# A change to a kernel

A Trainium2 kernel in raw Bass. Each change is traced through the code before it is run; then its result is given, and at the end why.

## The inputs

From the reference program:

~~~python
D_MODEL = 1024
BATCH = 1
SEQ = 1024
DEPTH = 1
CHUNK = 128
A_WIDTH = D_MODEL
A_GROUPS = 8
A_GROUP_DIM = A_WIDTH // A_GROUPS
N_HEADS = 16
HEAD_DIM = 64
B_WIDTH = N_HEADS * HEAD_DIM
DILATED_PATTERNS = ((128, 1), (512, 4), (2048, 16))
BLOCK = 128
N_BRANCHES = 2
EPS = 1e-6
NEG_INF = -1e30
IN_COLS = 3 * A_WIDTH + 4 * B_WIDTH + N_BRANCHES * D_MODEL
DEPTH_2 = 2
N_A = DEPTH_2 // 2
N_B = DEPTH_2 - N_A
EXPAND = 2
D_INNER = EXPAND * D_MODEL
SSM_HEAD_DIM = 64
SSM_HEADS = D_INNER // SSM_HEAD_DIM
N_GROUPS = 4
HEADS_PER_GROUP = SSM_HEADS // N_GROUPS
D_STATE = 128
CONV_K = 4
CONV_DIM = D_INNER + 2 * N_GROUPS * D_STATE
IN_PROJ_DIM = 2 * D_INNER + 2 * N_GROUPS * D_STATE + SSM_HEADS
DT_MIN = 0.001
DT_MAX = 0.1
SB_HEAD_DIM = 64
SB_HEADS = D_MODEL // SB_HEAD_DIM
SB_WIDTH = SB_HEADS * SB_HEAD_DIM
SB_BLOCK = 128
PLE_DIM = 256
NORM_EPS = 1e-6
_drawn_inputs = setup_inputs
def setup_inputs(seed=0):
    out = dict(first_inputs(seed))
    for name, value in second_inputs(seed + 1).items():
        if name != "x":
            out[name + "_2"] = value
    return out
def setup_inputs(seed=0):
    import zlib
    import numpy as np
    out = dict(_drawn_inputs(seed))
    spreads = {}
    factors = {'g_v': 6.271,
     'm_conv_b_2': 5.911,
     'kv_norm_2': 4.08,
     'k_norm_2': 8.0,
     's_norm_2': 4.242,
     'q_norm_2': 8.0,
     'ple_norm_2': 5.928}
    for name, (base, spread) in spreads.items():
        noise = np.random.default_rng([zlib.crc32(name.encode()), seed]).standard_normal(out[name].shape)
        drawn = base * np.exp(spread * noise) if base else spread * noise
        out[name] = __import__('jax').numpy.asarray(drawn.astype(out[name].dtype))
    for name, factor in factors.items():
        out[name] = (out[name] * factor).astype(out[name].dtype)
    return out
~~~

## The kernel

This version passes the check below. Parts that the changes do not touch are left out, as marked.

~~~python
from contextlib import ExitStack
import numpy as np
import concourse.bass as bass
from concourse import mybir
F32 = mybir.dt.float32
F32R = mybir.dt.float32r
ALU = mybir.AluOpType
ACT = mybir.ActivationFunctionType
P = 128
S = 1024
DM = 1024
KT = DM // P
# ... lines 13 to 16 left out
HD = 64
# ... lines 18 to 38 left out
class Kernel:
    def __init__(self, nc, ctx, io):
        self.nc, self.io = nc, io
        self.taken = []
        def sb(name, shape, dt=F32):
            return ctx.enter_context(nc.sbuf_tensor(name, shape, dt))
# ... lines 45 to 51 left out
        self.acc = sb("acc", [P, S])
# ... lines 53 to 57 left out
        self.w_hi = ctx.enter_context(nc.semaphore("w_hi"))
        self.w_lo = ctx.enter_context(nc.semaphore("w_lo"))
    def semaphores(self, prefix):
        def sem(name):
            self.taken.append(self.nc.alloc_semaphore(prefix + name))
            return self.taken[-1]
# ... lines 64 to 73 left out
        n0, count = FIRST[stage], STAGES[stage]
# ... lines 75 to 82 left out
    def split_lo(self, dve, lap, s):
        dve.wait_ge(self.w_hi, 2 * lap + (s + 1))
        dve.tensor_tensor(self.wlo[:, s, :, :], self.wraw[:, s, :, :],
                          self.whi[:, s, :, :].bitcast(F32), ALU.subtract).then_inc(self.w_lo, 1)
# ... lines 87 to 161 left out
def stage_v(K, x_sb, xhi, xlo, vN):
    nc, n0 = K.nc, FIRST["v"]
    with ExitStack() as ctx:
        sem = K.semaphores("v_")
# ... lines 166 to 168 left out
        scaled = ctx.enter_context(nc.sbuf_tensor("v_scaled", [P, 2, S], F32))
# ... lines 170 to 288 left out
    nc, io, n0 = K.nc, K.io, FIRST["ug"]
    with ExitStack() as ctx:
        sem = K.semaphores("ug_")
# ... lines 292 to 296 left out
        u, gate = K.sq[:, 0, :], K.sq[:, 1, :]
# ... lines 298 to 389 left out
    nc, n0 = K.nc, FIRST["pa"]
    with ExitStack() as ctx:
        sem = K.semaphores("pa_")
        gate, merged = K.sq[:, 0, :], K.sq[:, 1, :]
# ... lines 394 to 454 left out
ROW_AT = [(0, 640, 1408, 2304)[r % 4] for r in range(16)]
ROW_COLS = 3328
def turns_of(slot):
    return [(u, g) for u in range(8) for g in range(U_GROUPS[u])
            if slot == 2 * u + 2 + int(g >= (U_GROUPS[u] + 1) // 2)]
def half_done_slot(c, half):
    return SLOT_OF[(2 * c + half) * KT + KT - 1]
def stage_attention(K, D, xhi, xlo, stack, out, y_first):
    nc, io = K.nc, K.io
    name = "att"
    n0 = FIRST[name]
    TK, TQ, TV, TG = range(4)
    with ExitStack() as ctx:
        sem = K.semaphores(name + "_")
        sb = lambda n, shape: ctx.enter_context(nc.sbuf_tensor(f"{name}_{n}", shape, F32))
# ... lines 470 to 474 left out
        gT, y_sb = sb("gT", [P, 2, S]), sb("y", [P, S])
        qT, kT = K.sq[:, 0, :], K.sq[:, 1, :]
# ... lines 477 to 481 left out
        k_low = ctx.enter_context(nc.sbuf_tensor("att_k_low", [P, 2, S], F32R))
        zeroed = sem("zeroed")
# ... lines 484 to 491 left out
        qk, biased, ex = sem("qk"), sem("biased"), sem("ex")
        turn, t_hi, t_lo, pv, ri, even = sem("turn"), sem("t_hi"), sem("t_lo"), sem("pv"), sem("ri"), sem("even")
        reduce_go = sem("reduce_go")
        y_part, y_add, y_out, silu = sem("y_part"), sem("y_add"), sem("y_out"), sem("silu")
        q_hi, q_lo, k_hi, k_lo, stacked = sem("q_hi"), sem("q_lo"), sem("k_hi"), sem("k_lo"), sem("stacked")
# ... lines 497 to 499 left out
        with nc.Block() as block:
            @block.sync
            def _(sp):
# ... lines 503 to 518 left out
                sp.wait_ge(qk, 16 * (PAIRS - 1))
# ... lines 520 to 523 left out
            def _(pool):
                def stack_parts(P_, q):
                    pool.wait_ge(k_hi, P_ + 1)
                    pool.sem_inc(dma_go, 1)
# ... lines 528 to 533 stand in the diff
                    pool.dma_start(out[p, :, :], y_sb[:, :]).then_inc(y_left, 16)
                    pool.wait_ge(y_left, 16 * p + 16)
# ... lines 536 to 548 stand in the diff
            def _(pe):
                def units(p, a, b):
                    for u in range(a, b):
                        c, half, k = u // (2 * KT), (u // KT) % 2, u % KT
                        if half == 0 and k == 0:
                            pe.wait_ge(K.w_lo, 4 * p + (n0 + c + 1))
                        if k == 0:
                            pe.wait_ge(evac, 8 * p + (2 * c + half + 1))
                        last = K.products(pe, D[:, half * H:half * H + H], c % 2, k, k, xhi, xlo, half,
                                          k == 0, k == KT - 1)
                        if k == KT - 1:
                            last.then_inc(dn, 1)
                def turn_v(p, g):
# ... lines 562 to 564 left out
                    for c in range(4):
                        col = (4 * g + c) * P
                        last = pe.transpose(pV[:, c * P:c * P + P], vT[:, col:col + P], K.ident[:, :])
                    last.then_inc(v_turn, 1)
# ... lines 569 to 576 stand in the diff
                        c1 = min(c0 + H, (i + 1) * P)
                        pe.matmul(scores[:, c0:c1], stack[:, q, h, i * P:i * P + P], stack[:, q, 2 + h, c0:c1],
                                  start=True, stop=False)
                        last = pe.matmul(scores[:, c0:c1], stack[:, q, h, i * P:i * P + P],
                                         k_low[:, h, c0:c1], start=False, stop=True)
                    last.then_inc(qk, 1)
                def turn_weights(p, u, g):
# ... lines 584 to 586 left out
                    col = 0
                    for b in (2 * g, 2 * g + 1):
                        for r in (2 * u, 2 * u + 1):
                            if b <= ROWS[r][1]:
                                at = ROW_AT[r] + b * P
# ... lines 592 to 594 left out
                def values(p, q, u, g):
                    h, j, n = u // 4, u % 4, U_BEFORE[u] + g
                    if u == 0:
                        pe.wait_ge(v_lo, 2 * p + 2)
                    pe.wait_ge(t_lo, G_PAIR * p + (n + 3))
                    if g == 0:
                        pe.wait_ge(y_add, 8 * p + (u + 1))
                    for b in (2 * g, 2 * g + 1):
                        v = v1[:, q, b, :] if h else v0[:, b, :]
                        lone = b == 2 * j + 1
                        c0 = P if lone else 0
                        at = 2 * P * (b - 2 * g)
                        pe.matmul(pO[:, c0:2 * P], v, w_high[:, n % 2, at:at + 2 * P - c0], start=b == 0, stop=False)
                        last = pe.matmul(pO[:, c0:2 * P], v, w_low[:, n % 2, at:at + 2 * P - c0],
                                         start=False, stop=lone)
                    last.then_inc(pv, 1)
                def pair(p, q, more):
                    u = 0
                    for slot in range(19):
# ... lines 614 to 623 stand in the diff
                            turn_v(p + 1, slot - 17)
                pe.sem_inc(pv, 2)
                pe.sem_inc(turn, 4)
                for c in range(4):
                    units(0, 16 * c, 16 * c + 16)
                for g in range(2):
                    turn_v(0, g)
                pe.wait_ge(zeroed, 1)
# ... lines 632 to 637 left out
            def _(act):
                def split(p, c):
                    if not (isinstance(p, int) and p == 0 and c < 2):
                        act.wait_ge(dn, 8 * p + (2 * c - 2))
                    K.split_hi(act, 2 * p + (n0 // 2 + c // 2), c % 2)
                def high_v(p, q, g):
# ... lines 644 to 648 left out
                    act.activation(v1[:, q, 4 * g:4 * g + 4, HD:P], v[:, :, HD:P], ACT.Copy).then_inc(v_hi, 1)
                def gate(p, q):
                    act.wait_ge(evac, 8 * p + 10)
                    act.activation(gT[:, q, :], gT[:, q, :], ACT.Silu).then_inc(silu, 1)
                def high(p, q, c):
                    act.wait_ge(evac, 8 * p + (2 * c + 4))
                    src, at, done = (qT, 0, q_hi) if c == TQ else (kT, 2, k_hi)
                    for h in range(2):
                        rows_h = slice(HD * h, HD * h + HD)
                        last = act.activation(stack[rows_h, q, at + h, :], src[rows_h, :], ACT.Copy)
                    last.then_inc(done, 1)
# ... lines 660 to 672 left out
                def part_y(p, u):
                    h = u // 4
                    act.wait_ge(pv, G_PAIR * p + (U_BEFORE[u + 1] + 2))
                    act.wait_ge(y_add, 8 * p + (u + 1))
                    act.activation(part[HD * h:HD * h + HD, :], pO[HD - HD * h:P - HD * h, 0:2 * P],
# ... lines 678 to 696 stand in the diff
                                split(p + 1, 3)
                            for c in (TK, TQ):
                                if slot == half_done_slot(c, 1) + 1:
                                    high(p + 1, 1 - q, c)
                        if more and slot == half_done_slot(2, 1) + 1:
# ... lines 702 to 717 left out
                pair(6, 0, True)
# ... lines 719 to 729 stand in the diff
                    if c == TQ:
                        dve.scalar_tensor_tensor(dst, D[:, cols], HD ** -0.5, K.R[:, cols],
# ... lines 732 to 748 stand in the diff
                    dve.wait_ge(qk, 16 * p + (r + 1))
# ... lines 750 to 763 left out
                def low_v(p, q, g):
# ... lines 765 to 768 left out
                    dve.tensor_tensor(v1[:, q, 4 * g:4 * g + 4, 0:HD], v[:, :, HD:P],
                                      v1[:, q, 4 * g:4 * g + 4, HD:P].bitcast(F32), ALU.subtract).then_inc(v_lo, 1)
                def low_weights(p, u, g):
# ... lines 772 to 774 left out
                    dve.tensor_tensor(w_low[:, n % 2, 0:cols], turned[n % 2][:, 0:cols],
                                      w_high[:, n % 2, 0:cols].bitcast(F32), ALU.subtract).then_inc(t_lo, 1)
                def add_y(p, u):
                    h, j = u // 4, u % 4
                    rows_h = slice(HD * h, HD * h + HD)
                    dve.wait_ge(y_part, 8 * p + (u + 1))
                    if u == 0:
# ... lines 782 to 795 stand in the diff
                            add_y(p, slot // 2 - 2)
                        for unit, g in turns_of(slot - 1):
                            low_weights(p, unit, g)
                        if slot < 16:
                            add_bias(p, slot)
                        if more:
                            for c in range(4):
# ... lines 803 to 827 stand in the diff
                dve.sem_inc(y_add, 1)
# ... lines 829 to 840 stand in the diff
                    for q in range(2):
# ... lines 842 to 844 left out
def stage_pb(K, D, xhi, xlo, y_dram, y, yhi, ylo, spill, merged):
    nc, n0 = K.nc, FIRST["pb"]
    with ExitStack() as ctx:
        sem = K.semaphores("pb_")
        D2 = ctx.enter_context(nc.psum_tensor("pb_D2", [P, S], F32))
        gate, part_a = K.sq[:, 0, :], K.sq[:, 1, :]
        y_hi, y_lo, y_land = sem("y_hi"), sem("y_lo"), [sem(f"y_land{k}") for k in range(KT // 2)]
        mm, g_scaled, g_sig, prod, m_done, a_land = sem("mm"), sem("gs"), sem("sig"), sem("prod"), sem("merged"), sem("a_land")
# ... lines 853 to 912 left out
def stage_residual(K, name, src, xhi, xlo, f_sb, x_dram, src_dram=None):
    nc, n0 = K.nc, FIRST[name]
    with ExitStack() as ctx:
        sem = K.semaphores(name + "_")
# ... lines 917 to 975 left out
GC = GH * SD
# ... lines 977 to 981 left out
def stage_dt(K, x_sb, f_sb, xhi, xlo, dt, dte, acum, e_acum, e_end, acum_dram):
    nc, io = K.nc, K.io
    with ExitStack() as ctx:
        sem = K.semaphores("dt_")
        sb = lambda n, shape, dt=F32: ctx.enter_context(nc.sbuf_tensor("dt_" + n, shape, dt))
# ... lines 987 to 1114 left out
def stage_ssm(K, xhi, xlo, f_sb, dt, dte, acum, e_acum, e_end, acum_dram):
    nc, io, n0 = K.nc, K.io, FIRST["ssm"]
    with ExitStack() as ctx:
        sem = K.semaphores("ssm_")
        sb = lambda n, shape, dt=F32: ctx.enter_context(nc.sbuf_tensor("ssm_" + n, shape, dt))
# ... lines 1120 to 1126 left out
        BC = sb("BC", [P, 2, S])
# ... lines 1128 to 1137 left out
        y_sb = sb("y_sb", [P, GC])
# ... lines 1139 to 1149 left out
        silu, yz, y_hi, y_lo = sem("silu"), sem("yz"), sem("y_hi"), sem("y_lo")
# ... lines 1151 to 1183 left out
                def units(g, c, a, b):
                    for q in range(a, b):
                        half, k = q // KT, q % KT
                        if q == 0:
                            pe.wait_ge(K.w_lo, GROUP_TILES * g + (n0 + c + 1))
                        if k == 0:
                            pe.wait_ge(evac, OUTS * g + (2 * c + half + 1))
                        last = K.products(pe, D[:, half * H:half * H + H], c % 2, k, k, xhi, xlo, half,
                                          k == 0, k == KT - 1)
                        if k == KT - 1:
                            last.then_inc(dn, 1)
# ... lines 1195 to 1273 left out
                def split(g, m, outs):
                    act.wait_ge(dn, OUTS * g + outs)
                    K.split_hi(act, 7 * g + (n0 // 2 + m // 2), m % 2)
# ... lines 1277 to 1338 left out
                def split(g, m):
                    K.split_lo(dve, 7 * g + (n0 // 2 + m // 2), m % 2)
# ... lines 1341 to 1485 left out
AUX_SLOT = dict(k_square=6, k_sum=7, k_turn0=8, k_turn1=9, k_back0=10, k_back1=11, v_turn0=12,
                v_turn1=13, k_parts=12, k_low=17, q_parts=16, q_square=16, q_sum=17)
def stage_stick(K, xhi, xlo, f_sb, f_dram, stack, out):
    nc, io = K.nc, K.io
    name = "stick"
    n0 = FIRST[name]
    TK, TV, TQ, TG = range(4)
    with ExitStack() as ctx:
        sem = K.semaphores(name + "_")
        sb = lambda n, shape: ctx.enter_context(nc.sbuf_tensor(f"{name}_{n}", shape, F32))
# ... lines 1496 to 1501 left out
        gT, y_sb = sb("gT", [P, 2, S]), sb("y", [P, S])
        qT = sb("qT", [P, S])
# ... lines 1504 to 1508 left out
        k_low = ctx.enter_context(nc.sbuf_tensor("stick_k_low", [P, 2, S], F32R))
        zeroed = sem("zeroed")
# ... lines 1511 to 1515 left out
        q_pos, q_neg = sb("q_pos", [P, 2, 16]), sb("q_neg", [P, 2, 16])
# ... lines 1517 to 1521 left out
        kT = K.sq[:, 0, :]
        kRaw, square, kN = K.sq[:, 0, :], K.sq[:, 1, :], K.sq[:, 1, :]
# ... lines 1524 to 1529 stand in the diff
        turn, t_hi, t_lo, pv = sem("turn"), sem("t_hi"), sem("t_lo"), sem("pv")
        y_part, y_add, y_out, silu, gated = sem("y_part"), sem("y_add"), sem("y_out"), sem("silu"), sem("gated")
# ... lines 1532 to 1534 left out
        q_hi, q_lo, k_hi, k_lo, stacked = sem("q_hi"), sem("q_lo"), sem("k_hi"), sem("k_lo"), sem("stacked")
        y_left, y_free, dma_go = sem("y_left"), sem("y_free"), sem("dma_go")
        with nc.Block() as block:
            @block.sync
            def _(sp):
# ... lines 1540 to 1552 left out
                sp.wait_ge(qk, 16 * (PAIRS - 1))
# ... lines 1554 to 1557 left out
            def _(pe):
                def units(p, a, b):
                    for u in range(a, b):
                        c, half, k = u // (2 * KT), (u // KT) % 2, u % KT
                        if half == 0 and k == 0:
                            pe.wait_ge(K.w_lo, 4 * p + (n0 + c + 1))
                        if k == 0:
                            pe.wait_ge(evac, 8 * p + (2 * c + half + 1))
                        if isinstance(p, int) and p == 0 and u < KT:
                            pe.wait_ge(x_lo, k + 1)
                        last = K.products(pe, D[:, half * H:half * H + H], c % 2, k, k, xhi, xlo, half,
                                          k == 0, k == KT - 1)
                        if k == KT - 1:
                            last.then_inc(dn, 1)
                def turn_v(p, g):
# ... lines 1573 to 1577 left out
                    for c in range(4):
                        col = (4 * g + c) * P
# ... lines 1580 to 1591 left out
                def turn_k(p, g):
# ... lines 1593 to 1596 left out
                    for c in range(4):
                        col = (4 * g + c) * P
                        last = pe.transpose(pV[:, c * P:c * P + P], kRaw[:, col:col + P], K.ident[:, :])
                    last.then_inc(k_turn, 1)
                def back_k(p, g):
# ... lines 1602 to 1604 left out
                    for c in range(4):
                        col = (4 * g + c) * P
                        last = pe.transpose(pV[:, c * P:c * P + P], kN[:, col:col + P], K.ident[:, :])
                    last.then_inc(k_back, 1)
# ... lines 1609 to 1616 stand in the diff
                        c1 = min(c0 + H, (i + 1) * P)
                        pe.matmul(scores[:, c0:c1], stack[:, q, h, i * P:i * P + P], stack[:, q, 2 + h, c0:c1],
                                  start=True, stop=False)
                        pe.matmul(scores[:, c0:c1], stack[:, q, h, i * P:i * P + P],
                                  k_low[:, h, c0:c1], start=False, stop=c1 <= i * P)
                    pe.matmul(scores[:, i * P:i * P + P], identr[:, :], maskr[:, :],
                              start=False, stop=True).then_inc(qk, 1)
                def turn_weights(p, u, g):
# ... lines 1625 to 1627 left out
                    col = 0
                    for b in (2 * g, 2 * g + 1):
                        for r in (2 * u, 2 * u + 1):
                            if b <= ROWS[r][1]:
                                at = ROW_AT[r] + b * P
# ... lines 1633 to 1635 left out
                def values(p, q, u, g):
                    h, j, n = u // 4, u % 4, U_BEFORE[u] + g
                    if u == 0:
                        pe.wait_ge(v_lo, 2 * p + 2)
                    pe.wait_ge(t_lo, G_PAIR * p + (n + 3))
                    if g == 0:
                        pe.wait_ge(y_add, 8 * p + (u + 1))
                    for b in (2 * g, 2 * g + 1):
                        v = v1[:, q, b, :] if h else v0[:, b, :]
                        lone = b == 2 * j + 1
                        c0 = P if lone else 0
                        at = 2 * P * (b - 2 * g)
                        pe.matmul(pO[:, c0:2 * P], v, w_high[:, n % 2, at:at + 2 * P - c0], start=b == 0, stop=False)
                        last = pe.matmul(pO[:, c0:2 * P], v, w_low[:, n % 2, at:at + 2 * P - c0],
                                         start=False, stop=lone)
                    last.then_inc(pv, 1)
# ... lines 1652 to 1659 left out
                def pair(p, q, more):
                    u = 0
# ... lines 1662 to 1672 stand in the diff
                            aux(p + 1, slot)
# ... lines 1674 to 1676 left out
                units(0, 0, KT)
# ... lines 1678 to 1682 left out
                pe.wait_ge(zeroed, 1)
# ... lines 1684 to 1689 left out
            def _(act):
                def split(p, c):
                    if not (isinstance(p, int) and p == 0 and c < 2):
                        act.wait_ge(dn, 8 * p + (2 * c - 2))
                    if not (isinstance(p, int) and p == PAIRS):
                        act.wait_ge(w_gain, 4 * p + (c + 1))
                    K.split_hi(act, 2 * p + (n0 // 2 + c // 2), c % 2)
                def high_v(p, q, g):
# ... lines 1698 to 1702 left out
                    act.activation(v1[:, q, 4 * g:4 * g + 4, HD:P], v[:, :, HD:P], ACT.Copy).then_inc(v_hi, 1)
                def square_of(p, q, which):
                    act.wait_ge(evac, 8 * p + (2 * (TQ if which else TK) + 4))
# ... lines 1706 to 1714 left out
                def store_k(p, q, g):
                    act.wait_ge(k_back, 2 * p + (g + 1))
                    act.activation(kT[:, g * H:g * H + H], pV[:, :], ACT.Copy,
                                   scale=gains[:, 0:1]).then_inc(k_done, 1)
# ... lines 1719 to 1722 left out
                def high(p, q, c):
                    if c == TQ:
                        act.wait_ge(evac, 8 * p + (2 * TQ + 4))
                    else:
                        act.wait_ge(k_done, 2 * p + 2)
                    src, at, done = (qT, 0, q_hi) if c == TQ else (kT, 2, k_hi)
                    for h in range(2):
                        rows_h = slice(HD * h, HD * h + HD)
                        last = act.activation(stack[rows_h, q, at + h, :], src[rows_h, :], ACT.Copy)
                    last.then_inc(done, 1)
# ... lines 1733 to 1737 left out
                def gate(p, q):
                    act.wait_ge(evac, 8 * p + 10)
                    act.wait_ge(v_turn, 2 * p + 2)
                    act.activation(K.acc[:, :], gT[:, q, :], ACT.Sigmoid).then_inc(silu, 1)
                def weights(p, q, r):
                    h, i = ROWS[r]
                    n = (i + 1) * P
                    act.wait_ge(qk, 16 * p + (r + 1))
# ... lines 1746 to 1748 left out
                    u = r // 2
# ... lines 1750 to 1756 stand in the diff
                    n = U_BEFORE[u] + g
                    cols = 3 * P if g == u % 4 else 4 * P
# ... lines 1759 to 1761 left out
                def part_y(p, u):
                    h = u // 4
                    act.wait_ge(pv, G_PAIR * p + (U_BEFORE[u + 1] + 2))
                    act.wait_ge(y_add, 8 * p + (u + 1))
                    act.activation(part[HD * h:HD * h + HD, :], pO[HD - HD * h:P - HD * h, 0:2 * P],
                                   ACT.Copy).then_inc(y_part, 1)
                def pair(p, q, more):
# ... lines 1769 to 1778 stand in the diff
                            gate(p, q)
                        if more:
                            if slot == 0:
                                split(p + 1, 1)
                            if slot == half_done_slot(0, 1) + 1:
# ... lines 1784 to 1790 left out
                act.sem_inc(sig, 1)
# ... lines 1792 to 1810 left out
            def _(dve):
                def split(p, c):
                    K.split_lo(dve, 2 * p + (n0 // 2 + c // 2), c % 2)
# ... lines 1814 to 1830 stand in the diff
                    dve.wait_ge(v_hi, 2 * p + (g + 1))
                    v = pV[:, :].rearrange("p (c d) -> p c d", d=P)
                    dve.tensor_tensor(v0[:, 4 * g:4 * g + 4, HD:P], v[:, :, 0:HD],
                                      v0[:, 4 * g:4 * g + 4, 0:HD].bitcast(F32), ALU.subtract)
                    dve.tensor_tensor(v1[:, q, 4 * g:4 * g + 4, 0:HD], v[:, :, HD:P],
                                      v1[:, q, 4 * g:4 * g + 4, HD:P].bitcast(F32), ALU.subtract).then_inc(v_lo, 1)
                def low_weights(p, u, g):
# ... lines 1838 to 1840 left out
                    dve.tensor_tensor(w_low[:, n % 2, 0:cols], turned[n % 2][:, 0:cols],
                                      w_high[:, n % 2, 0:cols].bitcast(F32), ALU.subtract).then_inc(t_lo, 1)
                def add_y(p, u):
                    h, j = u // 4, u % 4
                    rows_h = slice(HD * h, HD * h + HD)
                    dve.wait_ge(y_part, 8 * p + (u + 1))
                    if u == 0:
# ... lines 1848 to 1857 stand in the diff
                    dve.wait_ge(recip, 2 * p + 1)
                def norm_k(p, g):
                    dve.wait_ge(k_turn, 2 * p + (g + 1))
                    r = k_inv[:, 8 * g:8 * g + 8].unsqueeze(2).to_broadcast([P, 8, HD])
                    dve.tensor_tensor(kN[:, g * H:g * H + H].rearrange("p (a d) -> p a d", d=HD),
                                      pV[:, :].rearrange("p (a d) -> p a d", d=HD), r, ALU.mult).then_inc(kn_done, 1)
                def inverse_q(p, q):
                    dve.wait_ge(rooted, 2 * p + 2)
                    dve.reciprocal(q_inv[:, :], q_root[:, :]).then_inc(recip, 1)
# ... lines 1867 to 1890 stand in the diff
                        if slot == AUX_SLOT[f"k_turn{g}"]:
                            norm_k(p, g)
                    if slot == AUX_SLOT["q_sum"]:
                        inverse_q(p, q)
                def pair(p, q, more):
                    for slot in range(19):
                        if slot == 0 and not more:
# ... lines 1898 to 1900 left out
                        for unit, g in turns_of(slot - 1):
# ... lines 1902 to 1909 stand in the diff
                                    if half_done_slot(c, half) + 1 == slot:
                                        scale(p + 1, 1 - q, c, half)
# ... lines 1912 to 1917 left out
                        if more and slot == half_done_slot(2, 1) + 1:
                            split(p + 2, 0)
                        if more:
                            aux(p + 1, 1 - q, slot)
# ... lines 1922 to 1928 stand in the diff
                dve.tensor_copy(maskr[:, :], raw_mask).then_inc(masks, 1)
# ... lines 1930 to 1932 left out
                dve.sem_inc(y_add, 1)
# ... lines 1934 to 1955 left out
            def _(pool):
                def gain(p, c):
                    n = (p + (n0 // 4)) * 2 + c // 2
                    pool.wait_ge(K.w_land[c % 2], 16 * n + 16)
                    g = K.vec[:, VEC["kv_norm"]:VEC["kv_norm"] + KT] if c in (TK, TV) else \
                        K.vec[:, VEC["s_norm"]:VEC["s_norm"] + KT]
                    tile = K.wraw[:, c % 2, :, :]
                    pool.tensor_tensor(tile, tile, g.unsqueeze(2).to_broadcast([P, KT, P]), ALU.mult).then_inc(w_gain, 1)
# ... lines 1964 to 1969 stand in the diff
                                       keep[:, r % 2, S - n + 1:S + 1], ALU.mult).then_inc(ex, 1)
                def stack_parts(p, q):
                    pool.wait_ge(k_hi, p + 1)
                    pool.sem_inc(dma_go, 1)
# ... lines 1974 to 1979 stand in the diff
                    pool.dma_start(out[p, :, :], y_sb[:, :]).then_inc(y_left, 16)
                def pair(p, q, more, more2):
# ... lines 1982 to 1987 stand in the diff
                            pool.sem_inc(y_free, 1)
                        if more and slot in (1, 3):
                            gain(p + 1, 2 + slot // 2)
                        if more2 and slot in (8, 14):
# ... lines 1992 to 1997 stand in the diff
                for c in range(4):
                    gain(0, c)
                pool.memset(k_low[:, :, :].bitcast(F32), 0.0).then_inc(zeroed, 1)
# ... lines 2001 to 2006 stand in the diff
                    for q in range(2):
# ... lines 2008 to 2025 left out
def stage_ple(K, layer, xhi, xlo, f_sb, unused, squared, out=None):
    nc, io, name = K.nc, K.io, f"ple{layer}"
    n0 = FIRST[name]
    KP = 2
    with ExitStack() as ctx:
        sem = K.semaphores(name + "_")
        sb = lambda n, shape, dt=F32: ctx.enter_context(nc.sbuf_tensor(f"{name}_{n}", shape, dt))
# ... lines 2033 to 2037 left out
        w_hi, w_lo = sb("w_hi", [P, KT, KP, P], F32R), sb("w_lo", [P, KT, KP, P], F32R)
        gate = K.sq
# ... lines 2040 to 2042 left out
        mm, pm, scaled, sig, gated, added = sem("mm"), sem("pm"), sem("scaled"), sem("sig"), sem("gated"), sem("added")
# ... lines 2044 to 2148 left out
def bass_program(nc, io, out):
    with ExitStack() as ctx:
        K = Kernel(nc, ctx, io)
        def tensors(stack, *names, dt=F32):
            return [stack.enter_context(nc.sbuf_tensor(n, [P, KT, S], dt)) for n in names]
# ... lines 2154 to 2159 left out
        with ExitStack() as b1:
            with ExitStack() as shared:
                stack = shared.enter_context(nc.sbuf_tensor("stack", [P, 2, 4, S], F32R))
            f_sb, = tensors(b1, "f1")
            with ExitStack() as b2:
# ... lines 2165 to 2190 left out
                with nc.sbuf_tensor("ple_in", [P, 4, S], F32) as unused:
# ... lines 2192 to 2204 left out
    u, v, gate, q, k, val, b_gate, g_a, g_b = weight_tiles(a["w_in"][0]).reshape(9, 8, P, KT, P)
# ... lines 2206 to 2259 left out
~~~

## The check

Each version is built for the chip and then run in the instruction-level simulator with its race detector on. The run must end, and the outputs must be finite and agree with the reference within bounds. A version can fail by a data race, a semaphore race, a deadlock, NaN or inf, wrong values, a read of memory that it has not written, or a refusal by the build. The simulator fills memory that was never written with NaN and refuses most reads of bytes that still belong to an earlier tile. The race detector takes semaphore waits and drains, with what follows from them, as order. Queue order serves between TensorE's matmuls and transposes, except in the row-tile case below; on another engine it does not order a compute instruction's write after an earlier compute instruction's read, whatever the distance. It also counts as data races, when nothing orders them, two engines on one PSUM bank and 32-partition quadrant, reads included; two matmuls from different row tiles of one tiling mode into one bank and quadrant; and two Pool instructions in which different Q7 cores both read or both write the same 16 partitions, the cores being counted from each operand's start partition. A wait on an engine's compute instruction covers its earlier compute instructions. Most reads of SBUF or PSUM bytes last written under another tensor's name are refused, padding included.

## Change 1, to the kernel above

~~~diff
--- before.py
+++ after.py
@@ -528,6 +528,28 @@
                     for h in range(2):
                         pool.dma_start(stack[HD - HD * h:P - HD * h, q, 2 + h, :],
                                        stack[HD * h:HD * h + HD, q, 2 + h, :]).then_inc(stacked, 16)
+                def low_k(p, q):
+                    pool.wait_ge(k_hi, p + 1)
+                    if not (isinstance(p, int) and p == 0):
+                        pool.wait_ge(qk, 16 * p)
+                    for h in range(2):
+                        rows_h = slice(HD * h, HD * h + HD)
+                        pool.tensor_tensor(k_low[rows_h, h, :], kT[rows_h, :],
+                                           stack[rows_h, q, 2 + h, :].bitcast(F32), ALU.subtract).then_inc(k_lo, 1)
+                        pool.wait_ge(k_lo, 2 * p + (h + 1))
+                def output(p, q):
+                    pool.wait_ge(y_add, 8 * p + 9)
+                    pool.wait_ge(silu, p + 1)
+                    pool.tensor_tensor(y_sb[:, :], y_sb[:, :], gT[:, q, :], ALU.mult).then_inc(y_out, 1)
+                def split(p, c):
+                    K.split_lo(pool, 2 * p + (n0 // 2 + c // 2), c % 2)
+                def ahead(p, q):
+                    split(p, 1)
+                    split(p, 2)
+                    stack_parts(p, q)
+                    split(p, 3)
+                    split(p + 1, 0)
+                    low_k(p, q)
                 def store(p):
                     pool.wait_ge(y_out, p + 1)
                     pool.sem_inc(dma_go, 1)
@@ -536,13 +558,22 @@
                     pool.sem_inc(y_free, 1)
                 pool.sem_inc(y_free, 1)
                 pool.memset(k_low[:, :, :].bitcast(F32), 0.0).then_inc(zeroed, 1)
+                pool.wait_ge(zeroed, 1)
+                split(0, 2)
                 stack_parts(0, 0)
+                low_k(0, 0)
+                split(0, 3)
+                split(1, 0)
                 with pool.Fori(0, 3) as i:
                     for q in range(2):
-                        stack_parts(2 * i + (q + 1), 1 - q)
+                        ahead(2 * i + (q + 1), 1 - q)
+                        output(2 * i + q, q)
                         store(2 * i + q)
-                stack_parts(7, 1)
+                ahead(7, 1)
+                output(6, 0)
                 store(6)
+                split(8, 1)
+                output(7, 1)
                 store(7)
                 pool.wait_ge(y_left, 16 * PAIRS)
             @block.tensor
@@ -569,8 +600,8 @@
                 def score(p, q, r):
                     h, i = ROWS[r]
                     if r == 0:
-                        pe.wait_ge(k_lo, p + 1)
-                        pe.wait_ge(q_lo, p + 1)
+                        pe.wait_ge(k_lo, 2 * p + 2)
+                        pe.wait_ge(q_lo, 2 * p + 2)
                         pe.wait_ge(stacked, 32 * p + 32)
                     pe.wait_ge(biased, 16 * p + (r + 1))
                     for c0 in range(0, (i + 1) * P, H):
@@ -614,10 +645,10 @@
                         if slot < 16:
                             score(p, q, slot)
                         n_units = UNITS[slot] if more else int(slot < 2 * KT)
+                        units(p + 1, u, u + n_units)
+                        u += n_units
                         for unit, g in turns_of(slot - 1):
                             values(p, q, unit, g)
-                        units(p + 1, u, u + n_units)
-                        u += n_units
                         for unit, g in turns_of(slot):
                             turn_weights(p, unit, g)
                         if more and slot in (17, 18):
@@ -678,19 +709,17 @@
                                    ACT.Copy).then_inc(y_part, 1)
                 def pair(p, q, more):
                     for slot in range(19):
-                        if slot == 0 and not more:
-                            split(p + 1, 1)
+                        if slot in range(5, 19, 2):
+                            part_y(p, slot // 2 - 2)
                         for unit, g in turns_of(slot - 1):
                             high_weights(p, unit, g)
-                        if slot in range(5, 19, 2):
-                            part_y(p, slot // 2 - 2)
                         if slot < 16:
                             weights(p, slot)
                         if slot == 1:
+                            split(p + 1, 1)
+                        if slot == 17:
                             gate(p, q)
                         if more:
-                            if slot == 0:
-                                split(p + 1, 1)
                             if slot == half_done_slot(0, 1) + 1:
                                 split(p + 1, 2)
                             if slot == half_done_slot(1, 1) + 1:
@@ -719,11 +748,11 @@
                 pair(7, 1, False)
             @block.vector
             def _(dve):
-                def split(p, c):
-                    K.split_lo(dve, 2 * p + (n0 // 2 + c // 2), c % 2)
                 def scale(p, q, c, half):
                     cols = slice(half * H, half * H + H)
                     dve.wait_ge(dn, 8 * p + (2 * c + half + 1))
+                    if c == TK and not (isinstance(p, int) and p == 0):
+                        dve.wait_ge(k_lo, 2 * p)
                     if c == TV and not (isinstance(p, int) and p == 0):
                         dve.wait_ge(v_turn, 2 * p)
                     dst = {TV: vT[:, cols], TQ: qT[:, cols], TK: kT[:, cols], TG: gT[:, q, cols]}[c]
@@ -732,17 +761,11 @@
                                                  ALU.mult, ALU.mult).then_inc(evac, 1)
                     else:
                         dve.tensor_tensor(dst, D[:, cols], K.R[:, cols], ALU.mult).then_inc(evac, 1)
-                def low(p, q, c):
-                    src, at, hi_done, done = (qT, 0, q_hi, q_lo) if c == TQ else (kT, 2, k_hi, k_lo)
-                    dve.wait_ge(hi_done, p + 1)
-                    if c == TK:
-                        dve.wait_ge(zeroed, 1)
-                    for h in range(2):
-                        rows_h = slice(HD * h, HD * h + HD)
-                        dst = stack[HD - HD * h:P - HD * h, q, h, :] if c == TQ else k_low[rows_h, h, :]
-                        last = dve.tensor_tensor(dst, src[rows_h, :], stack[rows_h, q, at + h, :].bitcast(F32),
-                                                 ALU.subtract)
-                    last.then_inc(done, 1)
+                def low_q(p, q, h):
+                    dve.wait_ge(q_hi, p + 1)
+                    rows_h = slice(HD * h, HD * h + HD)
+                    dve.tensor_tensor(stack[HD - HD * h:P - HD * h, q, h, :], qT[rows_h, :],
+                                      stack[rows_h, q, h, :].bitcast(F32), ALU.subtract).then_inc(q_lo, 1)
                 def add_bias(p, r):
                     h, i = ROWS[r]
                     n = (i + 1) * P
@@ -782,14 +805,8 @@
                         dve.wait_ge(y_free, p + 1)
                     dve.tensor_tensor(y_sb[rows_h, 2 * P * j:2 * P * j + 2 * P], pO[rows_h, 0:2 * P],
                                       part[rows_h, :], ALU.add).then_inc(y_add, 1)
-                def output(p, q):
-                    dve.wait_ge(y_add, 8 * p + 9)
-                    dve.wait_ge(silu, p + 1)
-                    dve.tensor_tensor(y_sb[:, :], y_sb[:, :], gT[:, q, :], ALU.mult).then_inc(y_out, 1)
                 def pair(p, q, more):
                     for slot in range(19):
-                        if slot == 0 and not more:
-                            split(p + 1, 1)
                         if 1 <= slot <= 16:
                             normalise(p, slot - 1)
                         if slot in range(5, 19, 2):
@@ -803,25 +820,15 @@
                                 for half in range(2):
                                     if half_done_slot(c, half) + 1 == slot:
                                         scale(p + 1, 1 - q, c, half)
-                            if slot == half_done_slot(TQ, 1) + 2:
-                                low(p + 1, 1 - q, TQ)
-                            if slot == 17:
-                                low(p + 1, 1 - q, TK)
-                            if slot == 0:
-                                split(p + 1, 1)
-                            if slot == half_done_slot(0, 1) + 1:
-                                split(p + 1, 2)
-                            if slot == half_done_slot(1, 1) + 1:
-                                split(p + 1, 3)
-                        if more and slot == half_done_slot(2, 1) + 1:
-                            split(p + 2, 0)
+                            for h in range(2):
+                                if slot == half_done_slot(TQ, 1) + 2 + h:
+                                    low_q(p + 1, 1 - q, h)
                         if more and slot == 18:
                             low_v(p + 1, 1 - q, 0)
                     if more:
                         scale(p + 1, 1 - q, 3, 1)
                         low_v(p + 1, 1 - q, 1)
                     add_y(p, 7)
-                    output(p, q)
                 dve.sem_inc(evac, 2)
                 dve.sem_inc(biased, 1)
                 dve.sem_inc(t_lo, 2)
@@ -829,12 +836,9 @@
                 for c in range(4):
                     for half in range(2):
                         scale(0, 0, c, half)
-                    if c < 2:
-                        split(0, c + 2)
-                    if c in (TQ, TK):
-                        low(0, 0, c)
-                    if c == 2:
-                        split(1, 0)
+                    if c == TQ:
+                        for h in range(2):
+                            low_q(0, 0, h)
                 for g in range(2):
                     low_v(0, 0, g)
                 with dve.Fori(0, 3) as i:
@@ -1524,6 +1528,7 @@
         dn, evac = sem("dn"), sem("evac")
         v_turn, v_hi, v_lo = sem("v_turn"), sem("v_hi"), sem("v_lo")
         qk, sig, scan, ex = sem("qk"), sem("sig"), sem("scan"), sem("ex")
+        kept = sem("kept")
         squared, summed, rooted, k_ready, q_ready = sem("squared"), sem("summed"), sem("rooted"), sem("k_ready"), sem("q_ready")
         k_turn, kn_done, k_back, k_done = sem("k_turn"), sem("kn_done"), sem("k_back"), sem("k_done")
         landed, masks, w_gain, recip = sem("landed"), sem("masks"), sem("w_gain"), sem("recip")
@@ -1609,8 +1614,8 @@
                 def score(p, q, r):
                     h, i = ROWS[r]
                     if r == 0:
-                        pe.wait_ge(k_lo, p + 1)
-                        pe.wait_ge(q_lo, p + 1)
+                        pe.wait_ge(k_lo, 2 * p + 2)
+                        pe.wait_ge(q_lo, 2 * p + 2)
                         pe.wait_ge(stacked, 32 * p + 32)
                     pe.wait_ge(sig, 16 * p + (r + 1))
                     for c0 in range(0, (i + 1) * P, H):
@@ -1662,11 +1667,11 @@
                     for slot in range(19):
                         if slot < 16:
                             score(p, q, slot)
-                        for unit, g in turns_of(slot - 1):
-                            values(p, q, unit, g)
                         if more:
                             units(p + 1, u, u + UNITS[slot])
                             u += UNITS[slot]
+                        for unit, g in turns_of(slot - 1):
+                            values(p, q, unit, g)
                         for unit, g in turns_of(slot):
                             turn_weights(p, unit, g)
                         if more:
@@ -1750,7 +1755,7 @@
                     act.wait_ge(turn, G_PAIR * p + (U_BEFORE[u - 1] + 4 if u >= 1 else 1))
                     col = 2 * i + h
                     act.activation(keep[:, r % 2, S - n:S], scores[:, 0:n], ACT.Sigmoid,
-                                   scale=q_neg[:, q, col:col + 1])
+                                   scale=q_neg[:, q, col:col + 1]).then_inc(kept, 1)
                     act.activation(rows[:, ROW_AT[r]:ROW_AT[r] + n], scores[:, 0:n], ACT.Sigmoid,
                                    scale=q_pos[:, q, col:col + 1]).then_inc(sig, 1)
                 def high_weights(p, u, g):
@@ -1769,10 +1774,10 @@
                     for slot in range(19):
                         if slot == 0 and not more:
                             split(p + 1, 1)
+                        if slot in range(5, 19, 2):
+                            part_y(p, slot // 2 - 2)
                         for unit, g in turns_of(slot - 1):
                             high_weights(p, unit, g)
-                        if slot in range(5, 19, 2):
-                            part_y(p, slot // 2 - 2)
                         if slot < 16:
                             weights(p, q, slot)
                         if slot == 0:
@@ -1814,17 +1819,17 @@
                 def scale(p, q, c, half):
                     cols = slice(half * H, half * H + H)
                     dve.wait_ge(dn, 8 * p + (2 * c + half + 1))
+                    if c == TK and not (isinstance(p, int) and p == 0):
+                        dve.wait_ge(k_lo, 2 * p)
                     if c == TV and not (isinstance(p, int) and p == 0):
                         dve.wait_ge(v_turn, 2 * p)
+                        dve.wait_ge(gated, p)
                     dst = {TV: vT[:, cols], TQ: qT[:, cols], TK: kRaw[:, cols], TG: gT[:, q, cols]}[c]
                     dve.tensor_tensor(dst, D[:, cols], K.R[:, cols], ALU.mult).then_inc(evac, 1)
-                def gate(p, q):
-                    dve.wait_ge(silu, p + 1)
-                    dve.tensor_tensor(gT[:, q, :], gT[:, q, :], K.acc[:, :], ALU.mult).then_inc(gated, 1)
                 def products(p, r):
                     h, i = ROWS[r]
                     n = (i + 1) * P
-                    dve.wait_ge(sig, 16 * p + (r + 2))
+                    dve.wait_ge(kept, 16 * p + (r + 1))
                     k = keep[:, r % 2, S - n:S][:, ::-1]
                     dve.tensor_tensor_scan(k, k, k, 1.0, ALU.mult, ALU.bypass).then_inc(scan, 1)
                 def low_v(p, q, g):
@@ -1848,10 +1853,6 @@
                         dve.wait_ge(y_free, p + 1)
                     dve.tensor_tensor(y_sb[rows_h, 2 * P * j:2 * P * j + 2 * P], pO[rows_h, 0:2 * P],
                                       part[rows_h, :], ALU.add).then_inc(y_add, 1)
-                def output(p, q):
-                    dve.wait_ge(y_add, 8 * p + 9)
-                    dve.wait_ge(gated, p + 1)
-                    dve.tensor_tensor(y_sb[:, :], y_sb[:, :], gT[:, q, :], ALU.mult).then_inc(y_out, 1)
                 def inverse_k(p):
                     dve.wait_ge(rooted, 2 * p + 1)
                     dve.reciprocal(k_inv[:, :], k_root[:, :]).then_inc(recip, 1)
@@ -1867,24 +1868,17 @@
                     dve.wait_ge(recip, 2 * p + 2)
                     dve.tensor_scalar(q_pos[:, q, :], q_inv[:, :], HD ** -0.5, None, ALU.mult)
                     dve.tensor_scalar(q_neg[:, q, :], q_inv[:, :], -HD ** -0.5, None, ALU.mult).then_inc(q_ready, 1)
-                def low(p, q, c):
-                    src, at, hi_done, done = (qT, 0, q_hi, q_lo) if c == TQ else (kT, 2, k_hi, k_lo)
-                    dve.wait_ge(hi_done, p + 1)
-                    if c == TK:
-                        dve.wait_ge(zeroed, 1)
-                    for h in range(2):
-                        rows_h = slice(HD * h, HD * h + HD)
-                        dst = stack[HD - HD * h:P - HD * h, q, h, :] if c == TQ else k_low[rows_h, h, :]
-                        last = dve.tensor_tensor(dst, src[rows_h, :], stack[rows_h, q, at + h, :].bitcast(F32),
-                                                 ALU.subtract)
-                    last.then_inc(done, 1)
+                def low_q(p, q, h):
+                    dve.wait_ge(q_hi, p + 1)
+                    rows_h = slice(HD * h, HD * h + HD)
+                    dve.tensor_tensor(stack[HD - HD * h:P - HD * h, q, h, :], qT[rows_h, :],
+                                      stack[rows_h, q, h, :].bitcast(F32), ALU.subtract).then_inc(q_lo, 1)
                 def aux(p, q, slot):
                     if slot == AUX_SLOT["k_sum"]:
                         inverse_k(p)
-                    if slot == AUX_SLOT["k_low"]:
-                        low(p, q, TK)
-                    if slot == AUX_SLOT["q_parts"] + 1:
-                        low(p, q, TQ)
+                    for h in range(2):
+                        if slot == AUX_SLOT["q_parts"] + 1 + h:
+                            low_q(p, q, h)
                     for g in range(2):
                         if slot == AUX_SLOT[f"v_turn{g}"]:
                             low_v(p, q, g)
@@ -1902,8 +1896,6 @@
                             low_weights(p, unit, g)
                         if slot < 16:
                             products(p, slot)
-                        if slot == 1:
-                            gate(p, q)
                         if more:
                             for c in range(4):
                                 for half in range(2):
@@ -1922,7 +1914,6 @@
                     if more:
                         scale(p + 1, 1 - q, 3, 1)
                     add_y(p, 7)
-                    output(p, q)
                 dve.sem_inc(evac, 2)
                 dve.wait_ge(landed, 32)
                 dve.tensor_copy(identr[:, :], K.ident[:, :]).then_inc(masks, 1)
@@ -1964,6 +1955,7 @@
                 def weigh(p, r):
                     h, i = ROWS[r]
                     n = (i + 1) * P
+                    pool.wait_ge(sig, 16 * p + (r + 2))
                     pool.wait_ge(scan, 16 * p + (r + 1))
                     row = rows[:, ROW_AT[r]:ROW_AT[r] + n]
                     pool.tensor_tensor(row, row,
@@ -1974,6 +1966,22 @@
                     for h in range(2):
                         pool.dma_start(stack[HD - HD * h:P - HD * h, q, 2 + h, :],
                                        stack[HD * h:HD * h + HD, q, 2 + h, :]).then_inc(stacked, 16)
+                def low_k(p, q):
+                    pool.wait_ge(k_hi, p + 1)
+                    if not (isinstance(p, int) and p == 0):
+                        pool.wait_ge(qk, 16 * p)
+                    for h in range(2):
+                        rows_h = slice(HD * h, HD * h + HD)
+                        pool.tensor_tensor(k_low[rows_h, h, :], kT[rows_h, :],
+                                           stack[rows_h, q, 2 + h, :].bitcast(F32), ALU.subtract).then_inc(k_lo, 1)
+                        pool.wait_ge(k_lo, 2 * p + (h + 1))
+                def output(p, q):
+                    pool.wait_ge(y_add, 8 * p + 9)
+                    pool.wait_ge(gated, p + 1)
+                    pool.tensor_tensor(y_sb[:, :], y_sb[:, :], gT[:, q, :], ALU.mult).then_inc(y_out, 1)
+                def gate(p, q):
+                    pool.wait_ge(silu, p + 1)
+                    pool.tensor_tensor(gT[:, q, :], gT[:, q, :], K.acc[:, :], ALU.mult).then_inc(gated, 1)
                 def store(p):
                     pool.wait_ge(y_out, p + 1)
                     pool.sem_inc(dma_go, 1)
@@ -1982,6 +1990,10 @@
                     for slot in range(19):
                         if slot < 16:
                             weigh(p, slot)
+                        if slot == 1:
+                            gate(p, q)
+                        if more and slot == AUX_SLOT["k_low"]:
+                            low_k(p + 1, 1 - q)
                         if slot == 2:
                             if not (isinstance(p, int) and p == 0):
                                 pool.wait_ge(y_left, 16 * p)
@@ -1992,6 +2004,7 @@
                             gain(p + 2, int(slot == 14))
                         if more and slot == AUX_SLOT["k_parts"] + 2:
                             stack_parts(p + 1, 1 - q)
+                    output(p, q)
                     store(p)
                 pool.sem_inc(ex, 2)
                 pool.wait_ge(masks, 4)
@@ -2001,6 +2014,8 @@
                 gain(1, 0)
                 gain(1, 1)
                 stack_parts(0, 0)
+                pool.wait_ge(zeroed, 1)
+                low_k(0, 0)
                 for p in range(2):
                     pair(p, p, True, True)
                 with pool.Fori(1, 3) as i:
~~~

### Trace

1. Hunks in order.
- Attention Pool: adds `low_k`, `output`, `split`, `ahead`. They touch `k_low`, `kT`, `stack`, `y_sb`, `gT`, `K.wlo`, and semaphores `k_lo`, `y_out`, `w_lo`. The prologue and loop are reordered.
- Attention PE: `score` waits `k_lo` and `q_lo` at 2p+2. `units` goes before `values`.
- Attention ACT: `part_y` before `high_weights`, `split(p+1,1)` at slot 1, `gate` at slot 17.
- Attention DVE: loses splits, K low and output. `low_q` is done per half, and scale TK waits `k_lo`.
- Stick: new `kept`. PE gets the same reorder, and ACT also has `part_y` before `high_weights`. DVE loses gate, output and K low, and scale TK/TV gain waits on `k_lo`/`gated`.
- Stick Pool: `weigh` waits `sig`. `low_k`, `gate` and `output` are added.

2. Pool core overlap. `low_k` with h=1 starts every operand at partition 64, so core 0 takes 64–79, which core 4 takes in a full-height instruction such as `split` or `weigh`. Could the two meet? After h=0 comes `pool.wait_ge(k_lo, 2 * p + (h + 1))`, value 2p+1. It covers h=0 and every older compute instruction on Pool. After h=1 the wait is 2p+2, before the next full instruction. h=0 starts at 0, so its cores agree with full ones. The Trainium skill's GPSIMD page asks for exactly a completion-semaphore wait between such instructions, and both are there. PSUM is not touched: `kT`, `stack`, `k_low`, `gT`, `y_sb`, `wraw`, `whi` and `wlo` are used as SBUF.

3. `k_low` order. The zero fill covers the halves not written. Attention waits `zeroed` directly after the memset; stick waits it before `low_k(0,0)`. For p>0, `pool.wait_ge(qk, 16 * p)` holds the write until all 16 rows of pair p-1 are scored: p=1 waits 16, p=7 waits 112. `qk` has no head start, since the bias add waits `16 * p + (r + 1)`. PE then needs `k_lo` 2p+2: 2 for p=0, 16 for p=7. The counts match two increments per pair.

4. Reuse of `kT`. DVE `scale(p, TK)` overwrites what Pool read for p-1. Its wait `k_lo >= 2*p` is the total after `low_k(p-1)`, so it closes. ACT `high(p, TK)` overwriting `stack` of pair p-2 follows scale through `evac` (stick: through the K chain and `k_done`), so it is behind the same reads. The stacking DMA only reads the rows that `low_k` reads; its destination is the other half. Could the wait deadlock? `score(p,0)` already needed the same 2p+2, so DVE's wait in pair p for p+1 asks for something already done.

5. Attention weights. Pool order: `split(0,2)`, `stack_parts(0)`, `low_k(0)`, `split(0,3)`, `split(1,0)`. Then `ahead(1)` gives (1,1),(1,2),(1,3),(2,0). The last `ahead(7)` gives (7,1),(7,2),(7,3),(8,0), then (8,1). That is the same list DVE had, with each tile once and in order, so `w_lo` counts hold and Pool is its only incrementer in the stage's printed code. Overwriting `wlo` while PE reads it is stopped by `w_hi`, raised only after ACT's `dn` wait. Tile (1,1): ACT waits dn 8, all of pair 0.

6. Could Pool's fixed order close a cycle? In pair p, Pool waits w_hi for (p+1,1) from ACT slot 1, then (p+1,2) and `k_hi`, both released around ACT slot `half_done_slot(0,1)+1`. It then waits (p+1,3), (p+2,0), qk 16(p+1), then y_add 8p+9. Each lies later in ACT/PE/DVE program order and none needs Pool's later work. Tile 1 at PE slot 1 or later needs only ACT slot 1, whose `weights(1)` needs a score issued before `units`. It would have to begin in slot 0, over 16 units there, to fail. The UNITS values are not printed; about four units a slot is a guess. `add_y(p+1,0)` waits y_free p+2, from `store(p)`, which precedes `ahead(p+2)`. No cycle is found.

7. PE and ACT reorder. Does `units` before `values` wait on something behind `values`? Its `evac` comes from a DVE scale no later than slot s. DVE slot s first runs, in attention, `normalise` of row s-1, then `add_y` (needs ACT `part_y` of s), `low_weights` (needs turns of s-1), then bias or products. `part_y(u)` at slot 2u+5 needs values from PE slots 2u+3 and 2u+4, because `turns_of` places unit u in slots 2u+2 and 2u+3. So none needs PE's values of slot s. Putting `part_y` ahead of `high_weights` is safe by the same numbers, and `values(u+1, g=0)` at slot 2u+5 still gets its `y_add`. PE order itself does not alter `turn`, `pv` or `dn` counts.

8. `output` on Pool. It waits y_add 8p+9: 1 initial plus 8(p+1). Attention `silu` p+1 comes from slot 17 in every pair, including the last. `gT[:, q]` is next written by `scale(p+2, TG)` late in pair p+1, after DVE's `add_y(p+1,0)` waited y_free p+2, hence after `store(p)` and `output(p)`. Stick raises y_free to p+2 at slot 2 of pair p+1, after y_left 16(p+1). That closes too, for both `y_sb` and `gT`.

9. Q low part. `low_q` raises `q_lo` twice per pair, matching 2p+2. It writes the opposite half of `stack` after `q_hi`. The `qT` overwrite by a later DVE scale waits `dn` of products PE issued after `score(p,0)`, which waited `q_lo`. In stick, h=1 falls in slot 18, inside `range(19)`. The prologue that calls `aux` for p=0 is left out, so whether it reaches slot 18 is not decided here.

10. Stick `kept`. It starts at 0 and rises once per row, so `products` waits 16p+r+1 where `sig` with one head start had 16p+r+2. The scan needs only `keep`, written by the first activation. `weigh` also reads `rows`, written by the second. Is that write ordered? `pool.wait_ge(sig, 16 * p + (r + 2))` closes it. DVE's later rewrite of `q_pos[:, q]` follows a `kept` wait of a newer ACT instruction, which covers the older reads. PE still overwrites `scores` only after `sig`.

11. Stick gate. ACT writes `K.acc`, Pool reads it and raises `gated` to p+1. `scale(p+1, TV)` waits `gated` p+1, needed if `vT` lies in `K.acc` (its definition is left out). Pool reaches the gate at slot 1 after `weigh(p,1)`; ACT's gate is at slot 0 and needs `v_turn` of pair p, finished in the previous pair. `output` waits `gated` before Pool reads its own write. `gain(p+1,2)` sits behind the gate at slot 1, with no dependency back.

12. Legality. Pool `tensor_tensor` now writes F32R (`wlo`, `k_low`) from SBUF with start partitions 0 or 64. The Trainium skill does not say anything against it, and the ops are plain subtracts with operand shapes that match. No buffer is added, only one semaphore.

13. Weighing. No fault follows from the printed lines. The riskiest new access is Pool's `low_k` write at partitions 64–127 beside full-height Pool work and PE's reads. The `k_lo` wait after each half and `pool.wait_ge(qk, 16 * p)` close it. Remaining risk lies in the omitted stick prologue and the F32R outputs on Pool. The forecast is a pass.

Verdict before the run: it passes the check (chance of passing: 82 in 100).

### Result

The version passed the check. It also gave the right result on a Trainium2 chip.

## Why change 1 passed

A near version failed with a data race:

~~~text
RaceCondition: Serialization hazard (Pool instruction with Q7 core 4 reading SBUF partitions 64-79 then Pool instruction with Q7 core 0 reading SBUF partitions 64-79): the earlier instruction is Pool instruction #61 and engine Pool is only synchronized with Pool instructions through #60 when the current instruction issues; two Q7 cores both reading, or both writing, the same 16 SBUF partitions at the same time can corrupt data and hang the Pool engine (seen on trn2 hardware). Make the Pool engine wait for the earlier instruction's completion before it issues the current one.
Earlier instruction:
[cut]
~~~

From that version to this one:

~~~diff
--- before.py
+++ after.py
@@ -535,7 +535,7 @@
                     for h in range(2):
                         rows_h = slice(HD * h, HD * h + HD)
-                        last = pool.tensor_tensor(k_low[rows_h, h, :], kT[rows_h, :],
-                                                  stack[rows_h, q, 2 + h, :].bitcast(F32), ALU.subtract)
-                    last.then_inc(k_lo, 1)
+                        pool.tensor_tensor(k_low[rows_h, h, :], kT[rows_h, :],
+                                           stack[rows_h, q, 2 + h, :].bitcast(F32), ALU.subtract).then_inc(k_lo, 1)
+                        pool.wait_ge(k_lo, 2 * p + (h + 1))
                 def output(p, q):
                     pool.wait_ge(y_add, 8 * p + 9)
@@ -601,5 +601,5 @@
                     h, i = ROWS[r]
                     if r == 0:
-                        pe.wait_ge(k_lo, p + 1)
+                        pe.wait_ge(k_lo, 2 * p + 2)
                         pe.wait_ge(q_lo, 2 * p + 2)
                         pe.wait_ge(stacked, 32 * p + 32)
@@ -753,5 +753,5 @@
                     dve.wait_ge(dn, 8 * p + (2 * c + half + 1))
                     if c == TK and not (isinstance(p, int) and p == 0):
-                        dve.wait_ge(k_lo, p)
+                        dve.wait_ge(k_lo, 2 * p)
                     if c == TV and not (isinstance(p, int) and p == 0):
                         dve.wait_ge(v_turn, 2 * p)
@@ -1615,5 +1615,5 @@
                     h, i = ROWS[r]
                     if r == 0:
-                        pe.wait_ge(k_lo, p + 1)
+                        pe.wait_ge(k_lo, 2 * p + 2)
                         pe.wait_ge(q_lo, 2 * p + 2)
                         pe.wait_ge(stacked, 32 * p + 32)
@@ -1821,5 +1821,5 @@
                     dve.wait_ge(dn, 8 * p + (2 * c + half + 1))
                     if c == TK and not (isinstance(p, int) and p == 0):
-                        dve.wait_ge(k_lo, p)
+                        dve.wait_ge(k_lo, 2 * p)
                     if c == TV and not (isinstance(p, int) and p == 0):
                         dve.wait_ge(v_turn, 2 * p)
@@ -1973,7 +1973,7 @@
                     for h in range(2):
                         rows_h = slice(HD * h, HD * h + HD)
-                        last = pool.tensor_tensor(k_low[rows_h, h, :], kT[rows_h, :],
-                                                  stack[rows_h, q, 2 + h, :].bitcast(F32), ALU.subtract)
-                    last.then_inc(k_lo, 1)
+                        pool.tensor_tensor(k_low[rows_h, h, :], kT[rows_h, :],
+                                           stack[rows_h, q, 2 + h, :].bitcast(F32), ALU.subtract).then_inc(k_lo, 1)
+                        pool.wait_ge(k_lo, 2 * p + (h + 1))
                 def output(p, q):
                     pool.wait_ge(y_add, 8 * p + 9)
~~~

The riskiest place is `low_k`, which this change moves from the Vector engine to Pool. Its `h=1` half starts every operand at partition 64, so Q7 core 0 works on 64–79. In a full-height Pool instruction such as `split`, core 4 works there. The rule is the check's, repeated by the message: where different Q7 cores both read, or both write, the same 16 partitions, Pool must wait for the earlier instruction's completion before it issues the later one.

The near version had no wait between the two halves and one `k_lo` increment at the end. Its message names core 4 reading 64–79, then core 0, with Pool synchronized only through #60. The message names no code line. The likely pair is the prologue's `split(0, 2)` and the `h=1` half of `low_k(0, 0)`, because the `h=0` half reads only 0–63, with cores 0–3.

Here each half increments `k_lo`, and `pool.wait_ge(k_lo, 2 * p + (h + 1))` follows. After `h=0` the wait at 2p+1 covers that half and every earlier Pool compute instruction. After `h=1` the wait at 2p+2 protects the next full-height one. The consumers are rescaled to match: `score` waits 2p+2, and the scale of the next K waits `2 * p`. In the passing kernel before the change the subtraction ran on the Vector engine, so no Q7 cores were involved.

The trace in hindsight. The forecast was right. Step 2 decided it: it found core 0 against core 4 on 64–79 and closed both sides with the waits at 2p+1 and 2p+2. Step 2 is false where it says the GPSIMD page "asks for exactly a completion-semaphore wait between such instructions": the page states it for reading partitions a different core wrote in the preceding instruction. The read-read case comes from the check's rule and the message.

The other counts recompute, including `qk` 16 and 112 and `k_lo` 2 and 16. Step 6's "about four units a slot" was a guess, since `UNITS` is not printed; it is three in slots 0 to 15. Steps 9 and 11 leaned on the left-out stick prologue and `vT` definition. The pass settles those doubts for the check, and the chip run gave right results, F32R outputs on Pool from step 12 included.

To carry over. When half-height work starting at partition 64 moves onto Pool, check for a completion wait on both sides of it against full-height Pool instructions, even where both only read. If each half then increments the semaphore, recount every wait on it.
